# A change to a kernel

A Trainium2 kernel in Tile. Each change is traced through the code before it is run; then its result is given, and at the end why.

## The inputs

From the reference program:

~~~python
D_MODEL = 2048
BATCH = 1
SEQ = 256
DEPTH = 1
ROPE_THETA = 500000.0
NORM_EPS = 1e-6
BLOCK = 128
MAX_POS_OFFSET = 1024
MLA_HEADS = D_MODEL // 128
MLA_NOPE = 128
MLA_ROPE = 64
MLA_V = 128
MLA_QK = MLA_NOPE + MLA_ROPE
MLA_KV_RANK = D_MODEL // 4
MLA_WIDTH = MLA_HEADS * MLA_V
DIL_GROUPS = ((128, 1), (512, 4), (2048, 16))
DIL_N_GROUPS = 3
DIL_HEADS = D_MODEL // 256
DIL_HEAD_DIM = 128
DIL_ROT = DIL_HEAD_DIM // 4
DIL_WIDTH = DIL_HEADS * DIL_HEAD_DIM
DIL_QKV = 3 * DIL_N_GROUPS * DIL_WIDTH
IN_SIZES = (MLA_HEADS * MLA_QK, MLA_KV_RANK + MLA_ROPE, MLA_WIDTH, DIL_QKV, DIL_WIDTH, D_MODEL, D_MODEL)
IN_SPLITS = (3072, 3648, 5696, 14912, 15936, 17984)
IN_TOTAL = 20032
kernel_name = 'hybrid_mla_dilated_gated_block'
_drawn_inputs = setup_inputs
def setup_inputs(seed: int = 0) -> dict:
    key = jax.random.key(seed)
    ks = jax.random.split(key, 16)
    def nrm(k, shape, fan_in):
        return jax.random.normal(k, shape, jnp.float32) * (fan_in ** -0.5)
    x = jax.random.normal(ks[0], (BATCH, SEQ, D_MODEL), jnp.float32)
    c = jax.random.normal(ks[1], (BATCH, D_MODEL), jnp.float32)
    offset = jax.random.randint(ks[2], (BATCH, 1), 0, MAX_POS_OFFSET, dtype=jnp.int32)
    positions = jnp.arange(SEQ, dtype=jnp.int32)[None, :] + offset
    w_ada = nrm(ks[3], (DEPTH, D_MODEL, 3 * D_MODEL), D_MODEL)
    b_ada = 0.02 * jax.random.normal(ks[4], (DEPTH, 3 * D_MODEL), jnp.float32)
    g_pre = 1.0 + 0.02 * jax.random.normal(ks[5], (DEPTH, D_MODEL), jnp.float32)
    g_post = 1.0 + 0.02 * jax.random.normal(ks[6], (DEPTH, D_MODEL), jnp.float32)
    w_in = nrm(ks[7], (DEPTH, D_MODEL, IN_TOTAL), D_MODEL)
    g_kv = 1.0 + 0.02 * jax.random.normal(ks[8], (DEPTH, MLA_KV_RANK), jnp.float32)
    w_kv_b = nrm(ks[9], (DEPTH, MLA_KV_RANK, MLA_HEADS * (MLA_NOPE + MLA_V)), MLA_KV_RANK)
    w_mla_proj = nrm(ks[10], (DEPTH, MLA_WIDTH, D_MODEL), MLA_WIDTH)
    w_dil_proj = nrm(ks[11], (DEPTH, DIL_WIDTH, D_MODEL), DIL_WIDTH)
    w_o = nrm(ks[12], (DEPTH, D_MODEL, D_MODEL), D_MODEL)
    return {'x': x, 'c': c, 'positions': positions, 'w_ada': w_ada, 'b_ada': b_ada,
            'g_pre': g_pre, 'g_post': g_post, 'w_in': w_in, 'g_kv': g_kv, 'w_kv_b': w_kv_b,
            'w_mla_proj': w_mla_proj, 'w_dil_proj': w_dil_proj, 'w_o': w_o}
def setup_inputs(seed=0):
    import zlib
    import numpy as np
    out = dict(_drawn_inputs(seed))
    spreads = {}
    factors = {'g_pre': 3.903, 'g_post': 5.243, 'g_kv': 8.0}
    for name, (base, spread) in spreads.items():
        noise = np.random.default_rng([zlib.crc32(name.encode()), seed]).standard_normal(out[name].shape)
        drawn = base * np.exp(spread * noise) if base else spread * noise
        out[name] = __import__('jax').numpy.asarray(drawn.astype(out[name].dtype))
    for name, factor in factors.items():
        out[name] = (out[name] * factor).astype(out[name].dtype)
    return out
~~~

## The kernel

This version passes the check below.

~~~python
from contextlib import ExitStack
import numpy as np
import concourse.bass as bass
import concourse.tile as tile
from concourse import mybir
from concourse._compat import with_exitstack
F32 = mybir.dt.float32
F32R = mybir.dt.float32r
I32 = mybir.dt.int32
AF = mybir.ActivationFunctionType
ALU = mybir.AluOpType
P = 128
S = 256
D = 2048
KC = D // P
EPS = 1e-6
THETA = 500000.0
NEG = -1e30
C_KVA = 3072
C_ZMLA = 3648
C_QKV = 5696
C_ZDIL = 14912
C_GLM = 15936
C_GLD = 17984
SC_MLA = 192.0 ** -0.5
SC_DIL = 128.0 ** -0.5
UL = 4
UK = 2
RAW = UL * 512
HALF = UK * 512
RAW_BUFS = 4
W_BUFS = 4
LEAD = 2
FIN = 1
H_BUFS = 3
QK_BUFS = 4
U_BUFS = 25
PIECES = ((0, 4), (4, 4), (8, 4), (12, 4))
T_ID = 0
T_FRQ = T_ID + P
T_ZER = T_FRQ + 32
T_MD0 = T_ZER + P
T_MD1 = T_MD0 + 3 * P
T_END = T_MD1 + 3 * S
def constant_table():
    t = np.zeros((P, T_END), np.float32)
    t[:, T_ID:T_ID + P] = np.eye(P, dtype=np.float32)
    r = 64
    inv = np.float32(1.0) / (np.float32(THETA) ** (np.arange(0, r, 2, dtype=np.float32) / np.float32(r)))
    t[:, T_FRQ:T_FRQ + 32] = inv.astype(np.float32)[None, :]
    rel0 = np.arange(P)[:, None] - np.arange(P)[None, :]
    rel1 = P + np.arange(P)[:, None] - np.arange(S)[None, :]
    def masks(rel):
        causal = rel >= 0
        return [causal & (rel <= 128), causal & (rel % 4 == 0), causal & (rel % 16 == 0)]
    t[:, T_MD0:T_MD0 + 3 * P] = np.where(np.concatenate(masks(rel0), 1), 0.0, NEG)
    t[:, T_MD1:T_MD1 + 3 * S] = np.where(np.concatenate(masks(rel1), 1), 0.0, NEG)
    return t
@with_exitstack
def hybrid_block(ctx: ExitStack, tc: tile.TileContext, x, c, positions, w_ada, b_ada, g_pre, g_post,
                 w_in, g_kv, w_kv_b, w_mla_proj, w_dil_proj, w_o, table, out):
    nc = tc.nc
    V, A, T = nc.vector, nc.scalar, nc.tensor
    cp = ctx.enter_context(tc.tile_pool(name="cp", bufs=1))
    wp = ctx.enter_context(tc.tile_pool(name="wp", bufs=2))
    up = ctx.enter_context(tc.tile_pool(name="up", bufs=U_BUFS))
    sp = ctx.enter_context(tc.tile_pool(name="sp", bufs=2))
    ps = ctx.enter_context(tc.tile_pool(name="ps", bufs=1, space=bass.MemoryType.PSUM))
    def slot(shape, name, dt=F32):
        return up.tile(shape, dt, tag="u", name=name)
    def acc_tile(name):
        return ps.tile([P, 2, 512], F32, tag="acc", bufs=2, name=name)
    def tp_tile(shape, name):
        return ps.tile(shape, F32, tag="b", bufs=4, name=name)
    xr = x[0].rearrange("(t p) d -> p t d", p=P)
    xn = []
    rows = cp.tile([68, P], F32, tag="rows", name="rows")
    tid = cp.tile([P, T_ZER], F32, tag="tid", name="tid")
    msk = cp.tile([P, T_END - T_ZER], F32, tag="msk", name="msk")
    nc.scalar.dma_start(rows[0:16], c[0].rearrange("(r p) -> r p", p=P))
    nc.scalar.dma_start(tid, table[:, 0:T_ZER])
    nc.scalar.dma_start(rows[16:48], b_ada[0, 0:4096].rearrange("(r p) -> r p", p=P))
    nc.scalar.dma_start(rows[48:64], g_pre[0].rearrange("(r p) -> r p", p=P))
    nc.scalar.dma_start(rows[64:68], g_kv[0].rearrange("(r p) -> r p", p=P))
    ident = tid[:, 0:P]
    frq = tid[:, T_FRQ:T_FRQ + 32]
    ones = cp.tile([P, P], F32, tag="ones", name="ones")
    V.memset(ones, 1.0)
    A.activation(rows[0:16], rows[0:16], AF.Silu)
    cols = cp.tile([P, 68], F32, tag="cols", name="cols")
    pt = tp_tile([P, 68], "pt_cols")
    T.transpose(pt, rows, ident[0:68, 0:68])
    V.tensor_copy(cols, pt)
    ccol = cols[:, 0:16]
    bsh, bsc, gpre = cols[:, 16:32], cols[:, 32:48], cols[:, 48:64]
    gkv = cols[:, 64:68]
    def rsqrt_mean(dst, ssq, n, name, w=2):
        hv = cp.tile([P, w], F32, tag=f"{name}v", name=f"{name}v")
        a = cp.tile([P, w], F32, tag=f"{name}w", name=f"{name}w")
        V.tensor_scalar(hv, ssq, 0.5 / n, 0.5 * EPS, op0=ALU.mult, op1=ALU.add)
        V.tensor_scalar(dst.bitcast(I32), hv.bitcast(I32), -0.5, 1597463007.0 - 2.0 ** 22,
                        op0=ALU.mult, op1=ALU.add)
        for _ in range(3):
            for t in range(w):
                y = dst[:, t:t + 1]
                V.tensor_scalar(a[:, t:t + 1], hv[:, t:t + 1], y, y, op0=ALU.mult, op1=ALU.mult)
            for t in range(w):
                y = dst[:, t:t + 1]
                V.scalar_tensor_tensor(y, a[:, t:t + 1], 1.5, y, op0=ALU.subtract, op1=ALU.mult, reverse0=True)
    colmul = cp.tile([P, KC], F32, tag="colmul", name="colmul")
    colsh = cp.tile([P, KC], F32, tag="colsh", name="colsh")
    def ada_steps(pi):
        a, nk = PIECES[pi]
        n = nk * P
        kb = RAW // (2 * n)
        acc = slot([P, 2, n], f"ada{pi}")
        steps = []
        src = w_ada[0].rearrange("(k p) (j d) -> p k j d", p=P, d=D)
        flat = acc.rearrange("p j n -> p (j n)")
        def one(k0, kn):
            raw = wp.tile([P, RAW], F32, tag="raw", bufs=RAW_BUFS, name=f"raw_a{pi}_{k0}")
            v = raw[:, :kn * 2 * n].rearrange("p (k j n) -> p k j n", j=2, n=n)
            for k in range(kn):
                nc.sync.dma_start(v[:, k], src[:, k0 + k, 0:2, a * P:a * P + n])
            for k in range(kn):
                kk = k0 + k
                w = raw[:, k * 2 * n:(k + 1) * 2 * n]
                if kk == 0:
                    V.tensor_scalar(flat, w, ccol[:, kk:kk + 1], None, op0=ALU.mult)
                else:
                    V.scalar_tensor_tensor(flat, w, ccol[:, kk:kk + 1], flat, op0=ALU.mult, op1=ALU.add)
        for k0 in range(0, KC, kb):
            steps.append(lambda k0=k0: one(k0, min(kb, KC - k0)))
        def finish():
            pt = tp_tile([P, 2, nk], f"pt_ada{pi}")
            for j in range(2):
                for b in range(nk):
                    T.matmul(pt[:, j, b:b + 1], acc[:, j, b * P:(b + 1) * P], ones[:, 0:1],
                             start=True, stop=True)
            V.tensor_add(colsh[:, a:a + nk], pt[:, 0, :], bsh[:, a:a + nk])
            sc = sp.tile([P, 4], F32, tag="adasc", name=f"adasc{pi}")
            V.tensor_add(sc[:, :nk], pt[:, 1, :], bsc[:, a:a + nk])
            V.scalar_tensor_tensor(colmul[:, a:a + nk], sc[:, :nk], 1.0, gpre[:, a:a + nk],
                                   op0=ALU.add, op1=ALU.mult)
        return steps, finish
    hT_h = [None] * 4
    hT_l = [None] * 4
    def make_h(pi):
        a, nk = PIECES[pi]
        for k in range(a, a + nk):
            q, b = divmod(k, 4)
            if b == 0:
                hT_h[q] = slot([P, 4, S], f"hTh{q}", F32R)
                hT_l[q] = slot([P, 4, S], f"hTl{q}", F32R)
            h = sp.tile([P, S], F32, tag="h", bufs=H_BUFS, name=f"h{k}")
            A.activation(hT_h[q][:, b, :], xnT[q][:, b, :], AF.Identity, bias=colsh[:, k:k + 1],
                         scale=colmul[:, k:k + 1])
            V.tensor_scalar(h, xnT[q][:, b, :], colmul[:, k:k + 1], colsh[:, k:k + 1],
                            op0=ALU.mult, op1=ALU.add)
            V.tensor_tensor(hT_l[q][:, b, :], h, hT_h[q][:, b, :].bitcast(F32), ALU.subtract)
    class Opd:
        def __init__(self, hi, lo):
            self.hi, self.lo = hi, lo
        def get(self, part, k, t):
            return part[k // 4][:, k % 4, t * P:(t + 1) * P]
    hT = Opd(hT_h, hT_l)
    def load(w, k0, nk, c0, n, name):
        raw = wp.tile([P, RAW], F32, tag="raw", bufs=RAW_BUFS, name=f"raw_{name}")
        nc.sync.dma_start(raw[:, :nk * n].rearrange("p (k n) -> p k n", n=n),
                          w[k0 * P:(k0 + nk) * P, c0:c0 + n].rearrange("(k p) n -> p k n", p=P))
        return raw
    def split_w(raw, m, name):
        whi = wp.tile([P, HALF], F32R, tag="whi", bufs=W_BUFS, name=f"whi_{name}")
        wlo = wp.tile([P, HALF], F32R, tag="wlo", bufs=W_BUFS, name=f"wlo_{name}")
        A.copy(whi[:, :m], raw)
        V.tensor_tensor(wlo[:, :m], raw, whi[:, :m].bitcast(F32), ALU.subtract)
        return whi, wlo
    def load_split(w, k0, nk, c0, n, name):
        raw = load(w, k0, nk, c0, n, name)
        step = HALF // 512 if n > 256 else HALF // 256
        parts = []
        for k in range(0, nk, step):
            kn = min(step, nk - k)
            parts.append((k0 + k, kn) + split_w(raw[:, k * n:(k + kn) * n], kn * n, f"{name}_{k}"))
        return parts
    def multiply(acc, opd, whi, wlo, k0, nk, n, start, stop, ts=(0, 1)):
        for ph in range(3):
            wt = wlo if ph == 2 else whi
            part = opd.lo if ph == 1 else opd.hi
            for k in range(nk):
                for t in ts:
                    T.matmul(acc[:, t, :n], opd.get(part, k0 + k, t), wt[:, k * n:(k + 1) * n],
                             start=start and ph == 0 and k == 0, stop=stop and ph == 2 and k == nk - 1)
    def unit(acc, opd, w, k0, nk, c0, n, start, stop, name):
        for k, kn, whi, wlo in load_split(w, k0, nk, c0, n, name):
            multiply(acc, opd, whi, wlo, k, kn, n, start and k == k0, stop and k + kn == k0 + nk)
    def group(opd, w, nk, c0, n, name):
        acc = acc_tile(f"acc_{name}")
        for k0 in range(0, nk, UL):
            unit(acc, opd, w, k0, UL, c0, n, k0 == 0, k0 + UL == nk, f"{name}_{k0}")
        return acc
    win = w_in[0]
    for q in range(4):
        t = slot([P, 2, 512], f"xn{q}")
        nc.sync.dma_start(t, xr[:, :, q * 512:(q + 1) * 512])
        xn.append(t)
    ssx = cp.tile([P, 2, 4], F32, tag="ssx", name="ssx")
    for q in range(4):
        for t in range(2):
            j = sp.tile([P, 768], F32, tag="sm", name=f"junk_x{q}{t}")
            A.activation(j[:, 0:512], xn[q][:, t, :], AF.Square, accum_out=ssx[:, t, q:q + 1])
    ssq = cp.tile([P, 2], F32, tag="ssq", name="ssq")
    V.reduce_sum(ssq, ssx, axis=mybir.AxisListType.X)
    rstd = cp.tile([P, 2], F32, tag="rstd", name="rstd")
    rsqrt_mean(rstd, ssq, D, "rx")
    xnT = [None] * 4
    def make_xnT(q):
        for t in range(2):
            A.activation(xn[q][:, t, :], xn[q][:, t, :], AF.Copy, scale=rstd[:, t:t + 1])
        xnT[q] = slot([P, 4, S], f"xnT{q}")
        for hp in range(2):
            pt = tp_tile([P, 2, 2, P], f"pt_x{q}{hp}")
            for b in range(2):
                for t in range(2):
                    cc = (hp * 2 + b) * P
                    T.transpose(pt[:, b, t, :], xn[q][:, t, cc:cc + P], ident)
            A.copy(xnT[q][:, 2 * hp:2 * hp + 2, :], pt.rearrange("p b t n -> p b (t n)"))
    make_xnT(0)
    gacc = [None, None]
    gg = [None, None]
    def gate_sum(n, k0):
        if k0 == 0 and n % 2 == 0:
            gacc[n // 2] = slot([P, 2, 512], f"gacc{n}")
        acc = gacc[n // 2][:, n % 2, :]
        raw = wp.tile([P, RAW], F32, tag="raw", bufs=RAW_BUFS, name=f"raw_g{n}_{k0}")
        v = raw.rearrange("p (k n) -> p k n", n=512)
        col = 2 * D + n * 512
        nc.sync.dma_start(
            v, w_ada[0, k0 * P:(k0 + UL) * P, col:col + 512].rearrange("(k p) n -> p k n", p=P))
        for k in range(UL):
            kk = k0 + k
            if kk == 0:
                V.tensor_scalar(acc, v[:, k, :], ccol[:, kk:kk + 1], None, op0=ALU.mult)
            else:
                V.scalar_tensor_tensor(acc, v[:, k, :], ccol[:, kk:kk + 1], acc, op0=ALU.mult, op1=ALU.add)
    def gate_finish(m):
        gg[m] = slot([P, 2, 512], f"gg{m}")
        for src, w, op in ((b_ada[0:1, 2 * D:3 * D], 0, ALU.add), (g_post[0:1, :], 1, ALU.mult)):
            b = slot([P, 2, 512], f"bg{m}{w}")
            nc.scalar.dma_start(b.rearrange("p a n -> p (a n)"),
                                src[:, m * 1024:(m + 1) * 1024].to_broadcast([P, 1024]))
            if w == 0:
                for a in range(2):
                    pt = tp_tile([P, 512], f"pt_g{m}{a}")
                    T.matmul(pt, ones, gacc[m][:, a, :], start=True, stop=True)
                    V.tensor_add(gg[m][:, a, :], pt, b[:, a, :])
            else:
                V.tensor_mul(gg[m], gg[m], b)
    gate_todo = [(n, k0) for n in range(4) for k0 in range(0, KC, UL)]
    def gate_some(cnt):
        for _ in range(min(cnt, len(gate_todo))):
            gate_sum(*gate_todo.pop(0))
    cosD = cp.tile([P, 2, 4, 32], F32, tag="cosD", name="cosD")
    sinD = cp.tile([P, 2, 4, 32], F32, tag="sinD", name="sinD")
    cosM = cp.tile([P, 2, 2, 64], F32, tag="cosM", name="cosM")
    sinM = cp.tile([P, 2, 2, 64], F32, tag="sinM", name="sinM")
    def rotary_tables():
        nc.sync.dma_start(msk, table[:, T_ZER:T_END])
        posi = cp.tile([2, P], I32, tag="posi", name="posi")
        nc.sync.dma_start(posi, positions[0].rearrange("(r p) -> r p", p=P))
        posf = cp.tile([2, P], F32, tag="posf", name="posf")
        V.tensor_copy(posf, posi)
        pt = tp_tile([P, 2], "pt_pos")
        T.transpose(pt, posf, ident[0:2, 0:2])
        posc = cp.tile([P, 2], F32, tag="posc", name="posc")
        V.tensor_copy(posc, pt)
        ang = cp.tile([P, 2, 32], F32, tag="ang", name="ang")
        nr = cp.tile([P, 2, 32], F32, tag="nr", name="nr")
        sn = cp.tile([P, 2, 32], F32, tag="sn", name="sn")
        cs = cp.tile([P, 2, 32], F32, tag="cs", name="cs")
        for t in range(2):
            V.tensor_scalar(ang[:, t, :], frq, posc[:, t:t + 1], None, op0=ALU.mult)
        magic = 12582912.0
        V.tensor_scalar(nr, ang, float(1.0 / (2.0 * np.pi)), magic, op0=ALU.mult, op1=ALU.add)
        V.tensor_scalar(nr, nr, magic, None, op0=ALU.subtract)
        c1 = 6.28125
        c2 = float(np.round((2.0 * np.pi - c1) * 2 ** 19) / 2 ** 19)
        c3 = float(2.0 * np.pi - c1 - c2)
        for cc in (c1, c2, c3):
            V.scalar_tensor_tensor(ang, nr, -cc, ang, op0=ALU.mult, op1=ALU.add)
        V.tensor_scalar(ang, ang, 3.1415925, -3.1415925, op0=ALU.min, op1=ALU.max)
        A.activation(sn, ang, AF.Sin)
        A.activation(cs, ang, AF.Sin, scale=0.5)
        V.tensor_mul(cs, cs, cs)
        V.tensor_scalar(cs, cs, -2.0, 1.0, op0=ALU.mult, op1=ALU.add)
        for h in range(2):
            for d in range(2):
                V.tensor_copy(cosM[:, :, h, d * 32:(d + 1) * 32], cs)
                V.tensor_scalar(sinM[:, :, h, d * 32:(d + 1) * 32], sn, 2.0 * d - 1.0, None, op0=ALU.mult)
        cs2 = cs.rearrange("p t (i two) -> p t i two", two=2)[:, :, :, 0]
        sn2 = sn.rearrange("p t (i two) -> p t i two", two=2)[:, :, :, 0]
        for h in range(4):
            for d in range(2):
                V.tensor_copy(cosD[:, :, h, d * 16:(d + 1) * 16], cs2)
                V.tensor_scalar(sinD[:, :, h, d * 16:(d + 1) * 16], sn2, 2.0 * d - 1.0, None, op0=ALU.mult)
    def rope(dst, src, cos, sin, r, name):
        m = src.shape[1]
        hf = r // 2
        t1 = sp.tile([P, 256], F32, tag="rt1", bufs=1, name=f"rt1_{name}")[:, :m * r].rearrange("p (m r) -> p m r", r=r)
        t2 = sp.tile([P, 256], F32, tag="rt2", bufs=1, name=f"rt2_{name}")[:, :m * r].rearrange("p (m r) -> p m r", r=r)
        V.tensor_tensor(t1, src, cos, ALU.mult)
        V.tensor_tensor(t2[:, :, 0:hf], src[:, :, hf:r], sin[:, :, 0:hf], ALU.mult)
        V.tensor_tensor(t2[:, :, hf:r], src[:, :, 0:hf], sin[:, :, hf:r], ALU.mult)
        V.tensor_tensor(dst, t1, t2, ALU.add)
    cosDm = cosD.rearrange("p t h r -> p (t h) r")
    sinDm = sinD.rearrange("p t h r -> p (t h) r")
    cosMm = cosM.rearrange("p t h r -> p (t h) r")
    sinMm = sinM.rearrange("p t h r -> p (t h) r")
    def dil_rope(quad):
        for s in range(2):
            for g in range(3):
                v = dil[s, g, quad].rearrange("p t (h e) -> p (t h) e", e=P)[:, :, 0:32]
                rope(v, v, cosDm, sinDm, 32, f"d{s}{g}{quad}")
    def split(hi, lo, src):
        A.copy(hi, src)
        V.tensor_tensor(lo, src, hi.bitcast(F32), ALU.subtract)
    def transpose_split(src, hi, lo, name):
        for hp in range(2):
            pt = tp_tile([P, 2, 2, P], f"pt_{name}{hp}")
            for b in range(2):
                for t in range(2):
                    cc = (hp * 2 + b) * P
                    T.transpose(pt[:, b, t, :], src[:, t, cc:cc + P], ident)
            v = pt.rearrange("p b t n -> p b (t n)")
            split(hi[:, 2 * hp:2 * hp + 2, :], lo[:, 2 * hp:2 * hp + 2, :], v)
    def softmax(srcs, mask, n, scale, name):
        sm = sp.tile([P, 768], F32, tag="sm", name=f"sm_{name}")
        st = sp.tile([P, 4], F32, tag="st", bufs=4, name=f"st_{name}")
        c0, top = 0, -3e38
        for src in srcs:
            w = src.shape[-1]
            V.tensor_tensor_reduce(sm[:, c0:c0 + w], src, mask[:, c0:c0 + w], 1.0, top,
                                   op0=ALU.add, op1=ALU.max, accum_out=st[:, 0:1])
            c0, top = c0 + w, st[:, 0:1]
        V.tensor_scalar(st[:, 1:2], st[:, 0:1], -scale, None, op0=ALU.mult)
        A.activation(sm[:, :n], sm[:, :n], AF.Exp, bias=st[:, 1:2], scale=scale, accum_out=st[:, 2:3])
        V.reciprocal(st[:, 3:4], st[:, 2:3])
        return sm, st[:, 3:4]
    def probs_t(sm, nb, name):
        pT = sp.tile([P, 6, P], F32, tag="pT", name=f"pT_{name}")
        for b0 in range(0, nb, 3):
            pt = tp_tile([P, 3, P], f"pt_p{name}{b0}")
            for b in range(3):
                T.transpose(pt[:, b, :], sm[:, (b0 + b) * P:(b0 + b + 1) * P], ident)
            A.copy(pT[:, b0:b0 + 3, :], pt)
        return pT
    def qk_t(qs, ks, name):
        pt = tp_tile([P, 4, P], f"pt_qk{name}")
        for t in range(2):
            T.transpose(pt[:, t, :], qs[t], ident)
            T.transpose(pt[:, 2 + t, :], ks[t], ident)
        qk = sp.tile([P, 4, P], F32, tag="qk", bufs=QK_BUFS, name=f"qk{name}")
        A.copy(qk, pt)
        return qk.rearrange("p (a t) n -> p a (t n)", a=2)
    md0 = msk[:, P:4 * P]
    md1 = msk[:, 4 * P:4 * P + 3 * S]
    mm = [msk[:, P:2 * P], msk[:, 0:2 * P]]
    bbT_h, bbT_l = [None, None], [None, None]
    def dil_attention(quad):
        bb = slot([P, 2, 512], f"bb{quad}")
        for h in range(4):
            hs = slice(h * P, (h + 1) * P)
            nm = f"D{quad}{h}"
            qk = [qk_t([dil[0, g, quad][:, t, hs] for t in range(2)],
                       [dil[1, g, quad][:, t, hs] for t in range(2)], f"{nm}{g}") for g in range(3)]
            for t in range(2):
                nk = (t + 1) * P
                n = 3 * nk
                srcs = []
                for gs in ((0, 1, 2),) if t == 0 else ((0, 1), (2,)):
                    sc = tp_tile([P, len(gs) * nk], f"s_{nm}{t}{gs[0]}")
                    for i, g in enumerate(gs):
                        T.matmul(sc[:, i * nk:(i + 1) * nk], qk[g][:, 0, t * P:(t + 1) * P],
                                 qk[g][:, 1, 0:nk], start=True, stop=True)
                    srcs.append(sc)
                sm, rl = softmax(srcs, md1 if t else md0, n, SC_DIL, f"{nm}{t}")
                pT = probs_t(sm, n // P, f"{nm}{t}")
                nb = 3 * (t + 1)
                pv = tp_tile([P, P], f"pv_{nm}{t}")
                for b in range(nb):
                    g, kt = divmod(b, t + 1)
                    T.matmul(pv, pT[:, b, :], dil[2, g, quad][:, kt, hs],
                             start=b == 0, stop=b == nb - 1)
                V.scalar_tensor_tensor(bb[:, t, hs], pv, rl, zd[quad][:, t, hs],
                                       op0=ALU.mult, op1=ALU.mult)
        bbT_h[quad] = slot([P, 4, S], f"bbTh{quad}", F32R)
        bbT_l[quad] = slot([P, 4, S], f"bbTl{quad}", F32R)
        transpose_split(bb, bbT_h[quad], bbT_l[quad], f"bb{quad}")
    dil = {}
    def dil_col(s, g, quad):
        return C_QKV + s * 3072 + (g * 8 + quad * 4) * P
    head = []
    for s in range(3):
        for g in range(3):
            dil[s, g, 0] = slot([P, 2, 512], f"d{s}{g}0")
            head.append((f"d{s}{g}0", dil_col(s, g, 0), 512, [(dil[s, g, 0], 0, 512)]))
    zd = [slot([P, 2, 512], f"zd{i}") for i in range(2)]
    kva = slot([P, 2, 512], "kva")
    kpe = cp.tile([P, 2, 64], F32, tag="kpe", name="kpe")
    head.append(("zd0", C_ZDIL, 512, [(zd[0], 0, 512)]))
    head.append(("kva0", C_KVA, 256, [(kva[:, :, 0:256], 0, 256)]))
    head.append(("kva1", C_KVA + 256, 320, [(kva[:, :, 256:512], 0, 256), (kpe, 256, 320)]))
    head.append(("zd1", C_ZDIL + 512, 512, [(zd[1], 0, 512)]))
    steps, finish = ada_steps(0)
    for st in steps:
        st()
    finish()
    make_h(0)
    for pi, (a, nk) in enumerate(PIECES):
        last = pi + 1 == len(PIECES)
        steps, finish = ([], None) if last else ada_steps(pi + 1)
        done = 0
        for gi, (nm, c0, n, dst) in enumerate(head):
            if pi == 0 and gi in (2, 5, 8):
                make_xnT(gi // 3 + 1)
            acc = acc_tile(f"acc_{nm}_{pi}")
            for k0 in range(a, a + nk, UL):
                kn = min(UL, a + nk - k0)
                unit(acc, hT, win, k0, kn, c0, n, k0 == a, k0 + kn == a + nk, f"{nm}_{k0}")
            for d, lo, hi in dst:
                if pi == 0:
                    A.copy(d, acc[:, :, lo:hi])
                else:
                    V.tensor_add(d, d, acc[:, :, lo:hi])
            want = min(len(steps), -(-len(steps) * (gi + 1) // (len(head) - LEAD)))
            while done < want:
                steps[done]()
                done += 1
            if not last and gi == len(head) - 1 - FIN:
                finish()
                make_h(pi + 1)
            if last and gi == 1:
                rotary_tables()
            if last and nm == "zd0":
                A.activation(zd[0], zd[0], AF.Silu)
                dil_rope(0)
                dil_attention(0)
    A.activation(zd[1], zd[1], AF.Silu)
    for g in range(3):
        for s in range(3):
            nm = f"d{s}{g}1"
            acc = group(hT, win, KC, dil_col(s, g, 1), 512, nm)
            dil[s, g, 1] = slot([P, 2, 512], nm)
            A.copy(dil[s, g, 1], acc)
    dil_rope(1)
    dil_attention(1)
    ssk = cp.tile([P, 2], F32, tag="ssk", name="ssk")
    for t in range(2):
        j = sp.tile([P, 768], F32, tag="sm", name=f"junk_kv{t}")
        A.activation(j[:, 0:512], kva[:, t, 0:512], AF.Square, accum_out=ssk[:, t:t + 1])
    rk = cp.tile([P, 2], F32, tag="rk", name="rk")
    rsqrt_mean(rk, ssk, 512, "rk")
    for t in range(2):
        V.tensor_scalar(kva[:, t, 0:512], kva[:, t, 0:512], rk[:, t:t + 1], None, op0=ALU.mult)
    ckv_h = slot([P, 4, S], "ckvh", F32R)
    ckv_l = slot([P, 4, S], "ckvl", F32R)
    for k in range(4):
        pt = tp_tile([P, 2, P], f"pt_ckv{k}")
        for t in range(2):
            T.transpose(pt[:, t, :], kva[:, t, k * P:(k + 1) * P], ident)
        h = sp.tile([P, S], F32, tag="h", bufs=H_BUFS, name=f"ckv{k}")
        V.tensor_scalar(h, pt.rearrange("p t n -> p (t n)"), gkv[:, k:k + 1], None, op0=ALU.mult)
        split(ckv_h[:, k, :], ckv_l[:, k, :], h)
    ckv = Opd([ckv_h], [ckv_l])
    kp = cp.tile([P, 2, P], F32, tag="kp", name="kp")
    for t in range(2):
        v = kpe[:, t:t + 1, :]
        rope(kp[:, t:t + 1, 0:64], v, cosM[:, t, 0:1, :], sinM[:, t, 0:1, :], 64, f"kp{t}")
    V.tensor_copy(kp[:, :, 64:128], kp[:, :, 0:64])
    pt = tp_tile([P, 2, P], "pt_kp")
    for t in range(2):
        T.transpose(pt[:, t, :], kp[:, t, :], ident)
    kpT = cp.tile([P, 2, S], F32, tag="kpT", name="kpT")
    V.memset(kpT, 0.0)
    V.tensor_copy(kpT[0:64, 0, :], pt[0:64].rearrange("p t n -> p (t n)"))
    V.tensor_copy(kpT[64:128, 1, :], pt[64:128].rearrange("p t n -> p (t n)"))
    aT_h, aT_l = [None] * 4, [None] * 4
    wkv = w_kv_b[0]
    for f in range(4):
        acc = group(hT, win, KC, C_ZMLA + f * 512, 512, f"zm{f}")
        zm = slot([P, 2, 512], f"zm{f}")
        A.activation(zm, acc, AF.Silu)
        av = slot([P, 2, 512], f"av{f}")
        for pr in range(2):
            j = 2 * f + pr
            gate_some(KC // UL // 2)
            acc = group(hT, win, KC, j * 384, 384, f"mq{j}")
            mq = slot([P, 2, 384], f"mq{j}")
            A.copy(mq, acc[:, :, 0:384])
            acc = group(ckv, wkv, 4, j * 512, 512, f"kv{j}")
            kv = slot([P, 2, 512], f"kv{j}")
            A.copy(kv, acc)
            qp = sp.tile([P, 2, P], F32, tag="h", bufs=H_BUFS, name=f"qp{j}")
            rope(qp.rearrange("p t (h r) -> p (t h) r", r=64),
                 mq.rearrange("p t (h e) -> p (t h) e", e=192)[:, :, 128:192], cosMm, sinMm, 64, f"q{j}")
            pt = tp_tile([P, 2, P], f"pt_qp{j}")
            for t in range(2):
                T.transpose(pt[:, t, :], qp[:, t, :], ident)
            qpT = sp.tile([P, 2, P], F32, tag="h", bufs=H_BUFS, name=f"qpT{j}")
            V.tensor_copy(qpT, pt)
            for h in range(2):
                nm = f"M{j}{h}"
                qk = qk_t([mq[:, t, h * 192:h * 192 + P] for t in range(2)],
                          [kv[:, t, h * S:h * S + P] for t in range(2)], nm)
                sc = tp_tile([P, 3 * P], f"s_{nm}")
                for t in (1, 0):
                    nk = (t + 1) * P
                    o = 0 if t else S
                    T.matmul(sc[:, o:o + nk], qk[:, 0, t * P:(t + 1) * P], qk[:, 1, 0:nk],
                             start=True, stop=False)
                    T.matmul(sc[:, o:o + nk], qpT[:, t, :], kpT[:, h, 0:nk], start=False, stop=True)
                sm = sp.tile([P, 768], F32, tag="sm", name=f"sm_{nm}")
                st = sp.tile([P, 8], F32, tag="stm", bufs=4, name=f"st_{nm}")
                for t in (1, 0):
                    nk = (t + 1) * P
                    o = 0 if t else S
                    V.tensor_tensor_reduce(sm[:, o:o + nk], sc[:, o:o + nk], mm[t], 1.0, -3e38,
                                           op0=ALU.add, op1=ALU.max, accum_out=st[:, t:t + 1])
                V.tensor_scalar(st[:, 2:4], st[:, 0:2], -SC_MLA, None, op0=ALU.mult)
                for t in (1, 0):
                    nk = (t + 1) * P
                    o = 0 if t else S
                    A.activation(sm[:, o:o + nk], sm[:, o:o + nk], AF.Exp, bias=st[:, 2 + t:3 + t], scale=SC_MLA,
                                 accum_out=st[:, 4 + t:5 + t])
                V.reciprocal(st[:, 6:8], st[:, 4:6])
                pT = probs_t(sm, 3, nm)
                pv = tp_tile([P, 2, P], f"pv_{nm}")
                vs = [kv[:, t, h * S + P:(h + 1) * S] for t in range(2)]
                T.matmul(pv[:, 1, :], pT[:, 0, :], vs[0], start=True, stop=False)
                T.matmul(pv[:, 1, :], pT[:, 1, :], vs[1], start=False, stop=True)
                T.matmul(pv[:, 0, :], pT[:, 2, :], vs[0], start=True, stop=True)
                hs = slice((2 * pr + h) * P, (2 * pr + h + 1) * P)
                for t in range(2):
                    V.scalar_tensor_tensor(av[:, t, hs], pv[:, t, :], st[:, 6 + t:7 + t], zm[:, t, hs],
                                           op0=ALU.mult, op1=ALU.mult)
        aT_h[f] = slot([P, 4, S], f"aTh{f}", F32R)
        aT_l[f] = slot([P, 4, S], f"aTl{f}", F32R)
        transpose_split(av, aT_h[f], aT_l[f], f"av{f}")
    aT = Opd(aT_h, aT_l)
    bbT = Opd(bbT_h, bbT_l)
    part = []
    for n in range(4):
        acc = group(hT, win, KC, C_GLD + n * 512, 512, f"gd{n}")
        sg = slot([P, 2, 512], f"sgd{n}")
        A.activation(sg, acc, AF.Sigmoid)
        acc = group(bbT, w_dil_proj[0], 8, n * 512, 512, f"yd{n}")
        V.tensor_mul(sg, sg, acc)
        part.append(sg)
    sgm = []
    for n in range(4):
        acc = group(hT, win, KC, C_GLM + n * 512, 512, f"gm{n}")
        sg = slot([P, 2, 512], f"sgm{n}")
        A.activation(sg, acc, AF.Sigmoid)
        sgm.append(sg)
    mT_h, mT_l = [], []
    for n in range(4):
        acc = group(aT, w_mla_proj[0], KC, n * 512, 512, f"ym{n}")
        V.tensor_mul(sgm[n], sgm[n], acc)
        V.tensor_add(part[n], part[n], sgm[n])
        hi = slot([P, 4, S], f"mTh{n}", F32R)
        lo = slot([P, 4, S], f"mTl{n}", F32R)
        transpose_split(part[n], hi, lo, f"m{n}")
        mT_h.append(hi)
        mT_l.append(lo)
        if n < 2:
            gate_finish(n)
    mT = Opd(mT_h, mT_l)
    ssq_o = cp.tile([P, 2, 5], F32, tag="sso", name="sso")
    xre = []
    for n in range(4):
        t = slot([P, 2, 512], f"xre{n}")
        nc.scalar.dma_start(t, xr[:, :, n * 512:(n + 1) * 512])
        xre.append(t)
    ov = [slot([P, 2, 512], f"ov{n}") for n in range(4)]
    outr = out[0].rearrange("(t p) d -> p t d", p=P)
    blocks = [(0, 512), (512, 512), (1024, 512), (1536, 256), (1792, 256)]
    def out_block(i, t, acc):
        c0, n = blocks[i]
        m, o = divmod(c0, 512)
        j = sp.tile([P, 768], F32, tag="sm", name=f"junk_o{i}{t}")
        A.activation(j[:, 0:n], acc[:, t, :n], AF.Square, accum_out=ssq_o[:, t, i:i + 1])
        V.tensor_mul(ov[m][:, t, o:o + n], acc[:, t, :n], gg[m // 2][:, m % 2, o:o + n])
    for i, (c0, n) in enumerate(blocks[:-1]):
        acc = acc_tile(f"acc_o{i}")
        step = RAW // n
        for k0 in range(0, KC, step):
            unit(acc, mT, w_o[0], k0, step, c0, n, k0 == 0, k0 + step == KC, f"o{i}_{k0}")
        for t in range(2):
            out_block(i, t, acc)
    c0, n = blocks[-1]
    acc = acc_tile("acc_last")
    step = RAW // n
    tiles = []
    for k0 in range(0, KC, step):
        tiles += load_split(w_o[0], k0, step, c0, n, f"last_{k0}")
    for t in range(2):
        for k, kn, whi, wlo in tiles:
            multiply(acc, mT, whi, wlo, k, kn, n, k == 0, k + kn == KC, (t,))
        out_block(4, t, acc)
        sq = cp.tile([P, 1], F32, tag=f"sq{t}", name=f"sq{t}")
        V.reduce_sum(sq, ssq_o[:, t, :], axis=mybir.AxisListType.X)
        ro = cp.tile([P, 1], F32, tag=f"ro{t}", name=f"ro{t}")
        rsqrt_mean(ro, sq, D, f"ro{t}", 1)
        for m in range(4):
            V.scalar_tensor_tensor(xre[m][:, t, :], ov[m][:, t, :], ro, xre[m][:, t, :],
                                   op0=ALU.mult, op1=ALU.add)
            (nc.sync if m % 2 else nc.scalar).dma_start(outr[:, t, m * 512:(m + 1) * 512], xre[m][:, t, :])
_INS = ("x", "c", "positions", "w_ada", "b_ada", "g_pre", "g_post", "w_in", "g_kv", "w_kv_b",
        "w_mla_proj", "w_dil_proj", "w_o")
def kernel(**inputs):
    import concourse.bacc as bacc
    from concourse.bass_utils import run_bass_kernel_spmd
    nc = bacc.Bacc("TRN2", target_bir_lowering=False, num_devices=1)
    arrays, args = {}, []
    for name in _INS:
        a = np.ascontiguousarray(inputs[name])
        arrays[f"in_{name}"] = a
        args.append(nc.dram_tensor(f"in_{name}", a.shape, mybir.dt.from_np(a.dtype), kind="ExternalInput").ap())
    tab = constant_table()
    arrays["table"] = tab
    args.append(nc.dram_tensor("table", tab.shape, F32, kind="ExternalInput").ap())
    args.append(nc.dram_tensor("out", (1, S, D), F32, kind="ExternalOutput").ap())
    with tile.TileContext(nc) as tc:
        hybrid_block(tc, *args)
    r = run_bass_kernel_spmd(nc, [arrays], core_ids=[0])
    return r.results[0]["out"]
~~~

## The check

Each version is built for the chip and then run in the instruction-level simulator with its race detector on. The run must end, and the outputs must be finite and agree with the reference within bounds. A version can fail by a data race, a semaphore race, a deadlock, NaN or inf, wrong values, a read of memory that it has not written, or a refusal by the build. The simulator fills memory that was never written with NaN and refuses most reads of bytes that still belong to an earlier tile. Tile gives a tile its slot at its first write; tiles of one tag take their slots in the order in which the code first writes them, while other ready work may be reordered; a deadlock over slots is found when the kernel is built.

## Change 1, to the kernel above

~~~diff
--- before.py
+++ after.py
@@ -33,7 +33,8 @@
 LEAD = 2
 FIN = 1
 H_BUFS = 3
-QK_BUFS = 4
+QK_BUFS = 8
+DIL_SPLIT = (1,)
 U_BUFS = 25
 PIECES = ((0, 4), (4, 4), (8, 4), (12, 4))
 T_ID = 0
@@ -354,14 +355,24 @@
                 T.transpose(pt[:, b, :], sm[:, (b0 + b) * P:(b0 + b + 1) * P], ident)
             A.copy(pT[:, b0:b0 + 3, :], pt)
         return pT
-    def qk_t(qs, ks, name):
+    def qk_t(qs, ks, name, parts=True):
         pt = tp_tile([P, 4, P], f"pt_qk{name}")
         for t in range(2):
             T.transpose(pt[:, t, :], qs[t], ident)
             T.transpose(pt[:, 2 + t, :], ks[t], ident)
-        qk = sp.tile([P, 4, P], F32, tag="qk", bufs=QK_BUFS, name=f"qk{name}")
-        A.copy(qk, pt)
-        return qk.rearrange("p (a t) n -> p a (t n)", a=2)
+        made = []
+        for i in range(2 if parts else 1):
+            made.append(sp.tile([P, 4, P], F32R if parts else F32, tag="qk", bufs=QK_BUFS, name=f"qk{i}{name}"))
+        if parts:
+            split(*made, pt)
+        else:
+            A.copy(made[0], pt)
+        return [m.rearrange("p (a t) n -> p a (t n)", a=2) for m in made]
+    def scores(dst, qk, t, nk, stop=True):
+        pairs = ((0, 0), (1, 0), (0, 1)) if len(qk) == 2 else ((0, 0),)
+        for i, (a, b) in enumerate(pairs):
+            T.matmul(dst, qk[a][:, 0, t * P:(t + 1) * P], qk[b][:, 1, 0:nk],
+                     start=i == 0, stop=stop and i + 1 == len(pairs))
     md0 = msk[:, P:4 * P]
     md1 = msk[:, 4 * P:4 * P + 3 * S]
     mm = [msk[:, P:2 * P], msk[:, 0:2 * P]]
@@ -372,7 +383,7 @@
             hs = slice(h * P, (h + 1) * P)
             nm = f"D{quad}{h}"
             qk = [qk_t([dil[0, g, quad][:, t, hs] for t in range(2)],
-                       [dil[1, g, quad][:, t, hs] for t in range(2)], f"{nm}{g}") for g in range(3)]
+                       [dil[1, g, quad][:, t, hs] for t in range(2)], f"{nm}{g}", quad in DIL_SPLIT) for g in range(3)]
             for t in range(2):
                 nk = (t + 1) * P
                 n = 3 * nk
@@ -380,8 +391,7 @@
                 for gs in ((0, 1, 2),) if t == 0 else ((0, 1), (2,)):
                     sc = tp_tile([P, len(gs) * nk], f"s_{nm}{t}{gs[0]}")
                     for i, g in enumerate(gs):
-                        T.matmul(sc[:, i * nk:(i + 1) * nk], qk[g][:, 0, t * P:(t + 1) * P],
-                                 qk[g][:, 1, 0:nk], start=True, stop=True)
+                        scores(sc[:, i * nk:(i + 1) * nk], qk[g], t, nk)
                     srcs.append(sc)
                 sm, rl = softmax(srcs, md1 if t else md0, n, SC_DIL, f"{nm}{t}")
                 pT = probs_t(sm, n // P, f"{nm}{t}")
@@ -480,12 +490,19 @@
     pt = tp_tile([P, 2, P], "pt_kp")
     for t in range(2):
         T.transpose(pt[:, t, :], kp[:, t, :], ident)
-    kpT = cp.tile([P, 2, S], F32, tag="kpT", name="kpT")
-    V.memset(kpT, 0.0)
-    V.tensor_copy(kpT[0:64, 0, :], pt[0:64].rearrange("p t n -> p (t n)"))
-    V.tensor_copy(kpT[64:128, 1, :], pt[64:128].rearrange("p t n -> p (t n)"))
+    kph = cp.tile([P, S], F32R, tag="kph", name="kph")
+    kpl = cp.tile([P, 2, S], F32R, tag="kpl", name="kpl")
+    kz = sp.tile([P, S], F32, tag="h", bufs=H_BUFS, name="kz")
+    V.memset(kz, 0.0)
+    flat = pt.rearrange("p t n -> p (t n)")
+    A.copy(kph, flat)
+    for h in range(2):
+        r, o = slice(h * 64, (h + 1) * 64), slice((1 - h) * 64, (2 - h) * 64)
+        V.tensor_tensor(kpl[r, h, :], flat[r], kph[r].bitcast(F32), ALU.subtract)
+        V.tensor_copy(kpl[o, h, :], kz[o])
     aT_h, aT_l = [None] * 4, [None] * 4
     wkv = w_kv_b[0]
+    mqs, mq_done = {}, 0
     for f in range(4):
         acc = group(hT, win, KC, C_ZMLA + f * 512, 512, f"zm{f}")
         zm = slot([P, 2, 512], f"zm{f}")
@@ -494,9 +511,15 @@
         for pr in range(2):
             j = 2 * f + pr
             gate_some(KC // UL // 2)
-            acc = group(hT, win, KC, j * 384, 384, f"mq{j}")
-            mq = slot([P, 2, 384], f"mq{j}")
-            A.copy(mq, acc[:, :, 0:384])
+            while mq_done < 384 * (j + 1):
+                acc = group(hT, win, KC, mq_done, 512, f"mq{mq_done // 512}")
+                for i in range(mq_done // 384, (mq_done + 511) // 384 + 1):
+                    lo, hi = max(mq_done, 384 * i), min(mq_done + 512, 384 * (i + 1))
+                    if lo == 384 * i:
+                        mqs[i] = slot([P, 2, 384], f"mq{i}")
+                    A.copy(mqs[i][:, :, lo - 384 * i:hi - 384 * i], acc[:, :, lo - mq_done:hi - mq_done])
+                mq_done += 512
+            mq = mqs[j]
             acc = group(ckv, wkv, 4, j * 512, 512, f"kv{j}")
             kv = slot([P, 2, 512], f"kv{j}")
             A.copy(kv, acc)
@@ -506,8 +529,12 @@
             pt = tp_tile([P, 2, P], f"pt_qp{j}")
             for t in range(2):
                 T.transpose(pt[:, t, :], qp[:, t, :], ident)
-            qpT = sp.tile([P, 2, P], F32, tag="h", bufs=H_BUFS, name=f"qpT{j}")
-            V.tensor_copy(qpT, pt)
+            qst = sp.tile([P, 2, S], F32R, tag="qst", name=f"qst{j}")
+            flat = pt.rearrange("p t n -> p (t n)")
+            for h in range(2):
+                r, o = slice(h * 64, (h + 1) * 64), slice((1 - h) * 64, (2 - h) * 64)
+                A.copy(qst[r, h, :], flat[r])
+                V.tensor_tensor(qst[o, h, :], flat[r], qst[r, h, :].bitcast(F32), ALU.subtract)
             for h in range(2):
                 nm = f"M{j}{h}"
                 qk = qk_t([mq[:, t, h * 192:h * 192 + P] for t in range(2)],
@@ -516,9 +543,10 @@
                 for t in (1, 0):
                     nk = (t + 1) * P
                     o = 0 if t else S
-                    T.matmul(sc[:, o:o + nk], qk[:, 0, t * P:(t + 1) * P], qk[:, 1, 0:nk],
-                             start=True, stop=False)
-                    T.matmul(sc[:, o:o + nk], qpT[:, t, :], kpT[:, h, 0:nk], start=False, stop=True)
+                    scores(sc[:, o:o + nk], qk, t, nk, False)
+                    qr = qst[:, h, t * P:(t + 1) * P]
+                    T.matmul(sc[:, o:o + nk], qr, kph[:, 0:nk], start=False, stop=False)
+                    T.matmul(sc[:, o:o + nk], qr, kpl[:, h, 0:nk], start=False, stop=True)
                 sm = sp.tile([P, 768], F32, tag="sm", name=f"sm_{nm}")
                 st = sp.tile([P, 8], F32, tag="stm", bufs=4, name=f"st_{nm}")
                 for t in (1, 0):
@@ -620,7 +648,7 @@
 def kernel(**inputs):
     import concourse.bacc as bacc
     from concourse.bass_utils import run_bass_kernel_spmd
-    nc = bacc.Bacc("TRN2", target_bir_lowering=False, num_devices=1)
+    nc = bacc.Bacc("TRN2", target_bir_lowering=False, num_devices=1, dynamic_dma_scratch_size=1024)
     arrays, args = {}, []
     for name in _INS:
         a = np.ascontiguousarray(inputs[name])
~~~

### Trace

**1. Hunks.**
- `QK_BUFS` 4→8 (SBUF tag "qk"); new `DIL_SPLIT = (1,)`.
- `qk_t` returns one F32 tile or an F32R hi/lo pair; new `scores`, 1 or 3 matmuls into PSUM tag "b".
- `dil_attention` passes `quad in DIL_SPLIT` and calls `scores`.
- `kpT` replaced by `kph`, `kpl` (pool cp) and `kz` (tag "h").
- `mqs`, `mq_done`: q projection in 512-column groups, tags "acc" and "u".
- `qpT` replaced by `qst` (new tag, 2 bufs), with writes into the opposite partition half.
- MLA scores: `scores(..., False)` plus two rope matmuls.
- `dynamic_dma_scratch_size=1024`.

**2. Tag "qk" slots.** Quad 0 holds 3 tiles per head and quad 1 holds 6, all read until t=1. Do 8 slots suffice? For the next head, the previous head's scores free the slots; they come earlier in program order and need nothing later. MLA holds 2 per head. `pt_qk` occupies a "b" slot, but "b" tiles are first written in code order, so the earlier head's `sc`, `pt_p` and `pv` already had theirs. No cycle forms.

**3. `split(*made, pt)`.** `A.copy(hi, src)` reads PSUM on ScalarE; `V.tensor_tensor(lo, src, hi.bitcast(F32), ...)` reads the same bank on VectorE. The second reads `hi`, so it follows the copy, and it has one PSUM input. `pt` is [128,4,128] fp32 = 2 KiB, one bank. Both tiles are written whole.

**4. `scores` and the written-bits.** Pairs (0,0),(1,0),(0,1) give hi·hi + lo·hi + hi·lo. Dilated, t=0: `sc` has 384 columns, g=0 at 0:128, g=1 at 128:256, g=2 at 256:384. Does g=1's `start` spoil g=0? The Trainium skill, "PSUM — Partial Sum Buffer", states that a first matmul clears bits, not data, over the bank. g=0's three matmuls precede g=1's first, and matmuls complete in program order, so nothing adds to g=0 later. In MLA, t=1 (columns 0:256) runs five matmuls, the last with `stop=True`, before t=0 (256:384) starts. Both operands of every new matmul are F32R; quad 0 stays F32 with F32.

**5. Key rope tiles.** `kp` columns 64:128 duplicate 0:64, so `flat` rows 0:64 and 64:128 both hold kᵀ for 256 positions. `kph` holds k_hi in both halves. h=0: r=0:64, o=64:128; `kpl[0:64,0]`=k_lo, `kpl[64:128,0]`=0. h=1: r=64:128, o=0:64, mirrored. All four quarters are written, `kz` by its memset first. Tag "h" has 3 bufs; `kz` is released after two copies that depend only on the memset.

**6. `qst` contents.** `qp` is [p, t, (h r)], so `flat` rows h·64:(h+1)·64 are head h's rope query, columns (t n). `qst[r,h]`=q_hi, `qst[o,h]`=q−q_hi. With `kph`, the contraction over 128 rows gives q_hi·k_hi + q_lo·k_hi. With `kpl[:,h]`, rows r give q_hi·k_lo and rows o give zero. For h=1, r=64:128 matches the half where `kpl[:,1]` holds k_lo. The sum equals the old product with `kpT` up to the lo·lo term.

**7. The shifted write.** `V.tensor_tensor(qst[o, h, :], flat[r], qst[r, h, :].bitcast(F32), ALU.subtract)` reads partitions 0:64 and writes 64:128 for h=0, the reverse for h=1. Is it legal? Both inputs start at the same partition, one in PSUM and one in SBUF. The Trainium skill, "VectorE: DVE Perf Modes", gives the compiler's refusal and the hang only for SBUF inputs with differing starts; its model tracks the output's start quadrant separately from the inputs'. The page on DVE state across instructions counts engine channels from each instruction's start partition. Starts 0 and 64 are quadrant boundaries, count 64. This supports legality without proving it; the risk stays open.

**8. Ordering around `qst`.** Sequence: ScalarE h=0, VectorE h=0, ScalarE h=1, VectorE h=1. ScalarE's h=1 read of `pt` rows 64:128 has no data link to VectorE's h=0 read of rows 0:64; they lie in different quadrants of the bank, and Tile serialises same-bank pairs of engines. Writes to `qst` are disjoint, and each subtraction follows its copy by read-after-write.

**9. The mq loop.**
- j=0: 0<384; group 0:512; i in 0..1. i=0 gets 0:384; i=1 is created, lo=384, hi=512, columns 0:128. done=512.
- j=1: 512<768; i in 1..2. i=1: lo=512, hi=768, columns 128:384 from acc 0:256. i=2 created, 768:1024, columns 0:256. done=1024.
- j=2: 1024<1152; i in 2..(1535//384=3). i=2: columns 256:384. i=3 created and filled, 1152:1536. done=1536.
- j=3: 1536<1536 false; `mqs[3]` is complete.
- j=4..6 repeat from 1536; at j=6, 2560<2688, i in 6..(3071//384=7), done=3072.
- j=7: no group. No empty slice occurs and no column reaches `C_KVA`=3072.

Every `mqs[j]` is full before `rope` reads it.

**10. Tag "u", 25 slots.** `mqs[j+1]` now lives across pair j, one more tile. Count in MLA: hT 8, bbT 4, ckv 2, gacc up to 2, zm, av, kv, mq, next mq 5, giving 21 plus aT. At f=0 that is at most 20 (only `gacc[0]` exists until j=4). f=1: 20+2=22. f=2: 21+4=25 during j=4 and j=5: `mqs[5]` is created at j=4, `mqs[6]` at j=5. At j=5's group, live tiles are 8+4+2+2+4+zm2+av2=22, plus `mqs[5]`, `mqs[6]`, `kv5`=25; `mqs[4]` and `kv4` release after pair 4. At the end of f=2: 22 less zm2, plus `mqs[6]`, aTh2, aTl2 = 24.

**11. f=3.** Base: 8+4+2+2+6=22, with `mqs[6]` 23, zm3 24. `av3` takes its slot at its first write, in pair 6's attention. In write order: `mqs[7]` 25, then `kv6` needs a 26th, then `av3` a 27th. Correction to step 10: 8+4+2+2+4+2 is 22, and that sum stands; the check is whether the base is overcounted. The passing code at j=6 holds 22+zm3+mq6+kv6+av3=26 by this count, above 25, so some tile must free. `gate_some(KC // UL // 2)` pops 2 of 16 per j; gacc[1] starts at entry 8, j=4, and both gacc live until `gate_finish`. hT is read through "gm"; bbT until "yd"; ckv until `kv7`. Recount: hT 8 + bbT 4 = 12, ckv 14, gacc 16, aT for f=0..2 adds 6 = 22.

**12. Resolving 26.** At j=6 the passing code writes zm3 (23), mq6 (24), kv6 (25), av3 (26). `mq6` must release before `av3`'s first write at h=0's end, but h=1's `qk_t` still reads `mq`. Those transposes need no "u" slot, yet their `pt_qk` is a "b" tile written after `pv` of h=0, and `pv` is held until `av3` is written. With 4 "b" bufs, `pt_qk` of h=1 takes another slot, finishes, and frees `mq6`. The count agrees with 25.

**13. New code at j=6.** Base 22, `mqs[6]` 23, zm3 24, `mqs[7]` 25 (written before `kv6`). `A.copy(kv, acc)` needs a slot. `mqs[6]` frees only after `qk_t`, which reads `kv6`; zm3 needs attention; `mqs[7]` needs pair 7; ckv needs `kv7`'s group. That group needs no "u" slot, and in PSUM it writes only "acc" (2 bufs): `acc_kv6` holds one, and `acc_kv7`, next in order since j=7 has no mq group, takes the other. Its matmuls finish, ckv_h and ckv_l release, and `kv6` and `av3` get slots. `kv7` takes `mqs[6]`'s afterwards. The build's scheduler may reorder ready work, so the cycle opens.

**14. SBUF per partition, KiB.** Old: up 100, wp 32+16+16=64, sp sm 6, pT 6, qk 8, h 3, rt 2, cp msk 5, cos/sin 4, kpT 2, remainder about 4: about 204. Growth: qk +8, qst +4, kph/kpl +1, about 217. With a 1 KiB scratch the limit is about 223. All DMAs are issued from sync or scalar, so the descriptor scratch is unused.

**15. Weighing.** Indices, values and ordering close. The tight point is "u" at j=6, opened only by `group(ckv, wkv, 4, ...)` for j=7 running early; a build deadlock is the main alternative, then refusal of step 7's write. A pass is forecast, narrowly.

Verdict before the run: it passes the check (chance of passing: 62 in 100).

### Result

The version passed the check. It also gave the right result on a Trainium2 chip.

## Why change 1 passed

A near version deadlocked:

~~~text
DeadlockException: Deadlock detected!
Tile qk0D102_4063 (needed by I-4065, InstTensorCopy from kernel.py::326) is waiting for a slot of tag 'qk' of pool 'sp' (bufs=4); all of that tag's slots are held by qk0D100_4045, qk0D101_4054, qk1D100_4046, qk1D101_4055.
Tile raw_mq1_0_4939 (needed by I-4940, InstDMACopy from kernel.py::170) is waiting for a slot of tag 'raw' of pool 'wp' (bufs=4); all of that tag's slots are held by raw_g0_0_4641, raw_g0_12_4932, raw_g0_4_4647, raw_g0_8_4926.
If the tiles on a line above must be live at the same time, raise bufs= for their tag or give some of them another tag.
  line 661, in kernel: with tile.TileContext(nc) as tc:
~~~

From that version to this one:

~~~diff
--- before.py
+++ after.py
@@ -34,5 +34,5 @@
 FIN = 1
 H_BUFS = 3
-QK_BUFS = 4
+QK_BUFS = 8
 DIL_SPLIT = (1,)
 U_BUFS = 25
~~~

The easiest place to break is the slot count of tag "qk". With `DIL_SPLIT = (1,)`, `qk_t` makes a hi and a lo tile per group, so a head of quad 1 holds 3 × 2 = 6 tiles. The earlier kernel held 3, which fitted in 4 slots.

All six must be live together. The t=0 softmax needs g=2's scores, while the tiles of g=0 and g=1 are read again at t=1. The t=1 `sc` tiles have tag "b" and follow t=0's `pT` transposes. The deciding rule comes from the check and the code: tiles of one tag are first written in code order, and a slot frees only after its tile's last use, for these "qk" tiles their last read.

`QK_BUFS = 8` covers the six; 6 or 7 is not run. With 4, the message shows the cycle: `qk0D102_4063` waits while `qk0D100_4045`, `qk1D100_4046`, `qk0D101_4054` and `qk1D101_4055` hold every slot. The "raw" line is likely a consequence: the `raw_g0` tiles wait on gate sums into `gacc`, a "u" tile written after the stalled attention's. That deadlock was found while building, so no program reached a chip.

This version's write into the opposite half of `qst` built and gave the right result on the chip.

The trace in hindsight. The forecast was right. Step 2 decided it: six "qk" tiles against 8 slots. Step 15 ranked tag "u" as the tight point; the near version failed on "qk".

Step 14's "remainder about 4" is false: `rows`, `tid`, `ones`, `cols`, `kpe`, `kp`, `posi`, `posf`, `ang`, `nr`, `sn` and `cs` total 5520 bytes, so the new sum is at least 218.4 KiB. Its limit of 223 was a guess about `dynamic_dma_scratch_size`; the build shows the tiles fit.

The build settles that "u" does not deadlock at j=6, though no message confirms the release route of steps 12 and 13. Step 10's "`mqs[j+1]` now lives across pair j" fails at j=3, where no group runs and `mqs[4]` is first written at j=4. Step 12's "`mq6` must release" is too strong: in the earlier kernel too, `kv7`'s group needs no "u" slot and could free `ckv_h` and `ckv_l`. The build and the chip run settle step 7's shifted write.

To carry over. When a change makes a helper return a hi/lo pair in place of one tile, recount the tiles of that tag that must be live together up to their last read, and compare the count with `bufs`.
